# A change to a kernel

A Trainium2 kernel in raw Bass. Each change is traced through the code before it is run; then its result is given, and at the end why.

## The inputs

From the reference program:

~~~python
D_MODEL = 1024
BATCH = 1
SEQ = 256
DEPTH = 2
N_META = 16
N_HEADS = 16
N_KV_HEADS = 4
HEAD_DIM = 64
GROUP = N_HEADS // N_KV_HEADS
WINDOW = 128
BLOCK = 128
ATTN_SCALE = 1.0 / math.sqrt(HEAD_DIM)
Q_DIM = N_HEADS * HEAD_DIM
KV_DIM = N_KV_HEADS * HEAD_DIM
QKV_DIM = Q_DIM + 2 * KV_DIM
NEG_INF = -1e30
NUM_BUCKETS = 32
MAX_EXACT = NUM_BUCKETS // 2
MAX_DISTANCE = 128
RWKV_HEAD = 64
RWKV_HEADS = D_MODEL // RWKV_HEAD
D_DECAY_LORA = 64
D_AAA_LORA = 64
D_GATE_LORA = 160
GN_EPS = 64e-5
D_FF = int(round(8 * D_MODEL / 3 / 256)) * 256
N_EXPERTS = 8
TOP_K = 2
D_FF_EXPERT = 7 * D_MODEL // 2
ALPHA = (2 * DEPTH) ** 0.25
BETA = (8 * DEPTH) ** -0.25
LN_EPS = 1e-5
N_ATTN = (DEPTH + 1) // 2
N_RWKV = DEPTH // 2
kernel_name = "hybrid_swa_sink_rwkv7_moe_deepnorm"
~~~

The reference program's inputs, by name, type and shape:

~~~text
x: float32 [1, 256, 1024]
meta_tokens: float32 [16, 1024]
rel_bias: float32 [32, 16]
ln_mix_g: float32 [2, 1024]
ln_mix_b: float32 [2, 1024]
ln_ffn_g: float32 [2, 1024]
ln_ffn_b: float32 [2, 1024]
attn_w_qkv: float32 [1, 1024, 1536]
attn_b_qkv: float32 [1, 1536]
attn_sinks: float32 [1, 16]
attn_w_o: float32 [1, 1024, 1024]
rwkv_mu: float32 [1, 6, 1024]
rwkv_w0: float32 [1, 1024]
rwkv_w1: float32 [1, 1024, 64]
rwkv_w2: float32 [1, 64, 1024]
rwkv_a0: float32 [1, 1024]
rwkv_a1: float32 [1, 1024, 64]
rwkv_a2: float32 [1, 64, 1024]
rwkv_g1: float32 [1, 1024, 160]
rwkv_g2: float32 [1, 160, 1024]
rwkv_k_k: float32 [1, 1024]
rwkv_k_a: float32 [1, 1024]
rwkv_r_k: float32 [1, 16, 64]
rwkv_w_rkv: float32 [1, 3, 1024, 1024]
rwkv_lnx_g: float32 [1, 1024]
rwkv_lnx_b: float32 [1, 1024]
rwkv_w_o: float32 [1, 1024, 1024]
ffn_w_gu: float32 [1, 1024, 5632]
ffn_w_down: float32 [1, 2816, 1024]
moe_router: float32 [1, 1024, 8]
moe_w_gu: float32 [1, 8, 1024, 7168]
moe_w_down: float32 [1, 8, 3584, 1024]
~~~

## The kernel

This version passes the check below. Parts that the changes do not touch are left out, as marked.

~~~python
from contextlib import ExitStack
import numpy as np
import concourse.bass as bass
from concourse import mybir
from concourse.alu_op_type import AluOpType as ALU
F32, I32 = mybir.dt.float32, mybir.dt.int32
F32R = mybir.dt.float32r
ACT = mybir.ActivationFunctionType
AX = mybir.AxisListType
P = 128
D = 1024
KC = D // P
N_META, SEQ = 16, 256
# ... lines 14 to 36 left out
LINE = 2 * T - 1
CH = 64
N_CH = -(-T // CH)
LEVELS = [2, 4, 8, 16, 32]
VECS = ["g0", "b0", "g1", "b1", "g2", "b2", "g3", "b3", "mu_r", "mu_k", "mu_v", "mu_w", "mu_a", "mu_g",
        "w0", "a0", "k_k", "k_a", "r_k", "lnx_g", "lnx_b", "b_q"]
# ... lines 43 to 48 stand in the diff
    parts = {}
    for c in range(N_CH):
        more = ["bk"] if c < N_CH - 1 else []
# ... lines 52 to 58 stand in the diff
        parts["y", c] = halves(["y"], c), halves(["y"], c)
        for i in range(2):
            parts[f"bonus{i}", c] = [("bonus", c, i, 0)], [("bonus", c, i, 0)]
        parts["s", c] = halves(["s"], c), halves(["st0", "st"], c)
    order = [("first", 0)] + [("level", 0, i) for i in range(len(levels_of(0)))]
    for c in range(N_CH):
        state = [("x", c), ("sa", c), ("y", c)] + ([("s", c)] if c < N_CH - 1 else [])
        if c == N_CH - 1:
            state[1:1], state[3:3] = [("bonus0", c)], [("bonus1", c)]
        ahead = []
        if c + 1 < N_CH:
            ahead = [("first", c + 1)] + [("level", c + 1, i) for i in range(len(levels_of(c + 1)))]
        while state or ahead:
            if state:
                order.append(state.pop(0))
# ... lines 74 to 81 stand in the diff
    return [b for b in LEVELS if b < tokens_of(c)]
PRE = {n: i + 1 for i, n in enumerate(["omk", "restart", "starts", "scan0", "scan1", "a_em", "sums", "k_em",
                                       "root", "k", "kk0", "kk1", "kk2", "a", "kk_e1", "wc", "st"])}
PRE_A = {n: i + 1 for i, n in enumerate(["e1", "em", "square0", "square", "kk", "em_omk", "sqrt"])}
ITEMS = [(x, m) for names, ms in (("wa", (0, 1)), ("g", (0, 1, 2, 3)), ("wa", (2, 3)), ("g", (4, 5, 6, 7)),
                              ("wa", (4, 5, 6, 7))) for m in ms for x in names]
R_BANK = [0, 1, 2, 3, 2, 3, 0, 1]
GROUP = 512
GROUPS = D_FFE // GROUP
SL_GROUP = 4
CAP = 96
# ... lines 93 to 105 left out
MASKS = ["low2", "low2T", "upper_eq", "upper"] + [f"off{b}" for b in LEVELS] + ["eye64"]
def build(nc, A, OUT):
    ctx = ExitStack()
    with ctx:
        def sb(name, shape, dtype=F32):
            return ctx.enter_context(nc.sbuf_tensor(name, shape, dtype))
        def sem(name):
            return ctx.enter_context(nc.semaphore(name))
# ... lines 114 to 122 left out
        mean_head = sb("mean_head", [P, P])
        vec = sb("vec", [P, N_VEC])
        wc = sb("wc", [P, KC, N_CH])
        flag = ctx.enter_context(nc.sbuf_tensor("flag", [P, 1], I32))
        with nc.sbuf_tensor("arena", [P, ARENA], F32) as arena, nc.sbuf_tensor("spare", [P, SPARE], F32) as spare:
# ... lines 128 to 133 left out
        PS = ctx.enter_context(nc.psum_tensor("PS", [P, 8, 512], F32))
        scratch = nc.dram_tensor("bias_lines", (HEADS, 2 * LINE), F32, kind="Internal").ap()
        def carve(start, *shape, memory=arena):
            n = int(np.prod(shape))
            assert start + n <= memory.shape[1], (start, shape)
            v = memory[:, start:start + n]
            if len(shape) == 1:
                return v
            names = "abcd"[:len(shape)]
            return v.rearrange(f"p ({' '.join(names)}) -> p {' '.join(names)}", **dict(zip(names, shape)))
        masks = carve(0, len(MASKS), CH, memory=spare)
        to_head = carve(len(MASKS) * CH, KC, HEADS, memory=spare)
        from_head = carve(len(MASKS) * CH + KC * HEADS, KC, P, memory=spare)[0:HEADS]
        def columns_of(l):
            return slice(N_META if l == 3 else 0, T)
        def v_of(name, m):
            return vec[:, VCOL[name] + m:VCOL[name] + m + 1]
        def v_all(name, n=T):
            return vec[:, VCOL[name]:VCOL[name] + KC].unsqueeze(2).broadcast_to([P, KC, n])
# ... lines 153 to 182 left out
        r_ = carve(0, KC, T)
        k_ = carve(2176, KC, T)
# ... lines 185 to 189 left out
        OV = 15232
# ... lines 191 to 195 left out
        mix = [carve(OV, KC, T), carve(0, KC, T), carve(OV, KC, T)]
        mix_hi = [sq_r, rounded("mix_k_hi", 6528, [P, KC, T]), sq_r]
        mix_lo = [rounded("mix_lo", OV, [P, KC, T]), rounded("mix_k_lo", 0, [P, KC, T])]
        mix_lo.append(mix_lo[0])
# ... lines 200 to 203 left out
        e1 = carve(OV + T * KC, KC, T)
        em = cum
        slot = [carve(OV + 512 * i, KC, CH) for i in range(7)]
        um, otm, xm, sam, st, *vnat = slot
        pair = [carve(OV + 512 * (7 + 2 * i), 2, KC, CH) for i in range(6)]
        b_ra, k_ra, bk_nat = pair[0:2], pair[2:4], pair[4:6]
        mrb, ltm = [x[:, 0] for x in b_ra], [x[:, 1] for x in b_ra]
        mrk, mak = [x[:, 0] for x in k_ra], [x[:, 1] for x in k_ra]
        bnat, knat = [x[:, 0] for x in bk_nat], [x[:, 1] for x in bk_nat]
# ... lines 213 to 218 stand in the diff
        hn_hi = rounded("hn_hi", 0, [P, TT, D])
        hn_lo = rounded("hn_lo", TT * D, [P, TT, D])
        hid_hi = sb("hid_hi", [P, FTE, CAP], F32R)
        hid_lo = sb("hid_lo", [P, FTE, CAP], F32R)
        experts = sb("experts", [P, ARENA - WORK_AT - 4 * TILES * P])
        w_hi = sb("w_hi", [P, 2, TILES * P], F32R)
# ... lines 225 to 239 left out
        before = next_of(EXPERTS, EXPERTS)
# ... lines 241 to 288 left out
        mixed, xx_steps = sem("mixed"), sem("shift_steps")
        rkv_kept = sem("rkv_kept")
        l1_ps, l1_kept = sem("lora_in_psum"), sem("lora_kept")
        l2_ps, l2_kept, g_kept = sem("lora_out_in_psum"), sem("lora_wa_kept"), sem("lora_g_kept")
        r_kept = sem("r_times_decay_kept")
        rk_steps, rk_set = sem("receptance_times_key"), sem("bonus_terms_set")
# ... lines 295 to 300 stand in the diff
        yn_rounded, yn_split = sem("expert_out_rounded"), sem("expert_out_split")
        slots_ps, slots_kept = sem("slot_gates_in_psum"), sem("slot_gates_kept")
        put_ps, put_kept = sem("puts_in_psum"), sem("puts_kept")
        z_whole = sem("all_experts_added")
        s_out = sem("out_stored")
        block = ctx.enter_context(nc.Block())
        @block.sync
        def _(sp):
# ... lines 309 to 336 left out
        def _(pool):
            pool.dma_start(bv[0:1, :], A["b_v"]).then_inc(s_bv, 16)
            pool.dma_start(sinks[:, :], A["sinks"].broadcast_to([P, HEADS])).then_inc(s_sinks, 16)
# ... lines 340 to 343 left out
            pool.dma_start(mean_head[:, :], A["squares"][:, 3 * P:4 * P]).then_inc(s_const, 16)
            pool.dma_start(masks[:, :, :], A["masks"]).then_inc(s_const, 16)
# ... lines 346 to 352 left out
            for t, (q0, qn, kn) in enumerate(Q_TILES):
                for s, k0, k1 in ((0, 0, N_META), (1, N_META, kn)):
                    src = bass.AP(tensor=scratch.tensor, offset=s * LINE + T - q0 - qn + k0,
                                  ap=[[1, qn], [2 * LINE, HEADS], [1, k1 - k0]])
                    pool.dma_start(bias_of(t)[0:qn, :, k0:k1], src).then_inc(s_bias[t], 16)
            pool.wait_ge(slab_used, SL_DN + 2)
            pool.dma_start(lora1[:, :, :], A["lora1"]).then_inc(s_lora1, 16)
            pool.dma_start(w2a2, A["lora2"][:, 0, :]).then_inc(s_lora2, 16)
# ... lines 361 to 371 stand in the diff
            pool.dma_start(places, A["places"][:, 0:PASSES * CAP + P]).then_inc(s_router, 16)
            pool.dma_start(ones[:, :], A["places"][:, PASSES * CAP + P:]).then_inc(s_router, 16)
        @block.tensor
        def _(pe):
            def products(n, b, width, pieces, tokens_stay=False, before=None):
# ... lines 377 to 380 left out
                for i, (c, hi, lo, out, start, stop) in enumerate(pieces):
                    if before is not None:
                        before(i)
                    w = w_hi[:, b, width * c:width * (c + 1)]
                    mm(out, w, hi, start, False)
                    last = mm(out, w, lo, False, False)
                last.then_inc(hi_free, 1)
                pe.wait_ge(slab_taken, n + 1)
                for c, hi, lo, out, start, stop in pieces:
                    last = mm(out, w_lo[:, b, width * c:width * (c + 1)], hi, False, stop)
                last.then_inc(slab_used, 1)
            def linear(base, outs, chunks, x_hi, x_lo, ready, kept=None, before_out=0):
                for n in range(base, base + outs * chunks // TILES):
                    tiles = [divmod((n - base) * TILES + t, chunks) for t in range(TILES)]
                    def before(t):
                        m, k = tiles[t]
                        if k == 0 and kept is not None and m + before_out >= 8:
                            pe.wait_ge(kept, m + before_out - 7)
                        if m == 0:
                            pe.wait_ge(ready[0], ready[1] + k)
                    products(n, n % 2, P, [(t, x_hi(k), x_lo(k), PS[:, m, 0:T], k == 0, k == chunks - 1)
                                           for t, (m, k) in enumerate(tiles)], before=before)
# ... lines 403 to 454 left out
            def parts(u):
# ... lines 456 to 522 left out
            for i, (name, m) in enumerate(ITEMS):
                at = slice(P * m, P * (m + 1))
# ... lines 525 to 554 left out
            for i in range(3):
                for n in range(SL_RKV + 4 * i, SL_RKV + 4 * (i + 1)):
                    base = SL_RKV + 4 * i
                    def before(t):
                        m, k = divmod((n - base) * TILES + t, KC)
                        if k == 0:
                            if i == 0:
                                bank_free(len(ITEMS) + m)
                            elif i == 1:
                                pe.wait_ge(rkv_kept, m + 1)
                            elif m < 4:
                                pe.wait_ge(rkv_kept, 8 + m + 1)
                            elif m < 6:
# ... lines 568 to 580 left out
            def head_sums(square, x, wait, value, done):
                pe.wait_ge(wait, value)
                for m in range(KC):
                    mm = pe.matmul(PS[:, m, 0:T], square, x(m), start=True, stop=True)
                mm.then_inc(done, 1)
# ... lines 586 to 595 left out
            def per_head(g, b, n_out, width, *pairs, col=0):
                for m in range(4 * g, 4 * g + 4):
                    at = col + CH * (m - 4 * g)
                    for i, (lhsT, rhs) in enumerate(pairs):
                        for p in range(2):
                            mm = pe.matmul(PS[64 * p:64 * p + n_out, b + g, at:at + width],
                                           lhsT(m, p), rhs(m, p), start=i == 0, stop=i == len(pairs) - 1)
                mm.then_inc(c_pe, 1)
            def by_feature(x, c):
                return lambda m, p: x[64 * p:64 * p + 64, m, CH * c:CH * c + tokens_of(c)]
            def by_token(x, c, width):
                return lambda m, p: x[64 * p:64 * p + tokens_of(c), m, 0:width]
            def with_r_kk(x, c, g, b):
                n = tokens_of(c)
                for m in range(4 * g, 4 * g + 4):
                    out = PS[:, b + g, 2 * CH * (m % 4):2 * CH * (m % 4 + 1)].rearrange("p (k t) -> p k t", k=2)
                    for p in range(2):
                        mm = pe.matmul(out[64 * p:64 * p + n, :, 0:n], by_feature(x, c)(m, p),
                                       r_kk[64 * p:64 * p + 64, :, T * m + CH * c:T * m + CH * c + n],
                                       start=True, stop=True)
                mm.then_inc(c_pe, 1)
            def transposed(g, b, col, x, n):
                for m in range(4 * g, 4 * g + 4):
                    for p in range(2):
                        mm = pe.matmul(PS[64 * p:64 * p + n, b + g, col + CH * (m % 4):col + CH * (m % 4 + 1)],
                                       x(m, p), masks[64 * p:64 * p + 64, MASKS.index("eye64"), :],
# ... lines 622 to 632 stand in the diff
                if part == "first":
                    A, B, K, V = (by_feature(x, c) for x in (kk, a_, k_, v_))
                    for g in range(2):
                        if c:
                            dv(g, "t+", c - 1, len(levels_of(c - 1)) - 1)
                        with_r_kk(a_, c, g, 0)
                    for g in range(2):
                        with_r_kk(k_, c, g, 2)
                    for g in range(2):
                        dv(g, "b_ra", c)
                        transposed(g, 0, 256, V, n)
                        per_head(g, 0, n, n, (A, B))
                    if c < N_CH - 1:
                        for g in range(2):
                            dv(g, "k_ra", c)
                            transposed(g, 2, 0, B, n)
                            transposed(g, 2, 256, K, n).then_inc(c_pe, 1)
                elif part == "level":
                    i = level[0]
# ... lines 652 to 662 stand in the diff
                        pairs.append((by_feature(kk, c), state))
                    for g in range(2):
                        dv(g, "vnat", c)
                        if c:
                            dv(g, "st", c - 1)
                            dv(g, "y", c - 1)
                        per_head(g, 4, n, CH, *pairs)
                elif part == "sa":
                    for g in range(2):
                        dv(g, "xm", c)
                        dv(g, "t+", c, last)
                        per_head(g, 6, n, CH, (by_token(ttm[q], c, n), by_token(xm, c, CH)))
                elif part == "y":
                    pairs = [(by_token(sam, c, CH), by_token(mrb[q], c, n)),
                             (by_token(vnat[q], c, CH), by_token(mrk[q], c, n))]
                    if c:
# ... lines 679 to 684 stand in the diff
                    pe.wait_ge(rk_set, N_CH)
                    for g in range(2):
                        if i:
                            dv(0, "bonus", c, 0)
                        else:
                            dv(g, "t+", c, last)
                    for m in range(4):
                        mm = pe.matmul(PS[:, m, 0:T], same_head[:, :], z[:, 4 * i + m, :], start=True, stop=True)
                    mm.then_inc(c_pe, 1)
                else:
# ... lines 695 to 701 stand in the diff
            layer_norm(2)
            pe.wait_ge(ln_act[2], LN_READY + 7)
            pe.wait_ge(s_router, 64)
            def tokens_at(t):
                return slice(N_META + P * t, N_META + P * (t + 1))
            for t in range(TT):
# ... lines 708 to 726 left out
            def gather(o):
                pe.wait_ge(hn_split, TT * o + TT)
                for j in range(JOBS):
# ... lines 730 to 732 left out
                    for i, (rows, kept, done) in enumerate(((hn_hi, x_hi_kept, x_hi_ps), (hn_lo, x_lo_kept, x_lo_ps))):
                        if j >= 4:
                            pe.wait_ge(kept, JOBS * o + (j - 3))
                        for t in range(TT):
                            mm = pe.matmul(PS[:, 2 * (j % 4) + i, 0:HALF], rows[:, t, P * k:P * k + P],
# ... lines 738 to 754 left out
            def scatter(q, e, part):
                pe.wait_ge(yn_split, 2 * q + (part + 1))
                if part:
                    pe.wait_ge(zsum[3], 4 * q + 3)
                for m in range(4 * part, 4 * part + 4):
# ... lines 760 to 763 left out
            def expert(o, q, e):
                def hidden_transposed(g):
# ... lines 766 to 768 left out
                    elif g == 0 and e:
                        pe.wait_ge(zsum[3], 4 * q + 1)
                    elif g == 0:
# ... lines 772 to 779 left out
                for i in range(SL_EXPERT):
                    g, part = i // SL_GROUP, i % SL_GROUP
                    at = slice(CAP * e, CAP * (e + 1))
# ... lines 783 to 824 left out
        def _(act):
            def round_slab(n):
# ... lines 827 to 830 left out
                act.activation(w_hi[:, n % 2, :], ring[:, n % SLOTS, :], ACT.Copy).then_inc(hi_set, 1)
# ... lines 832 to 846 left out
            for k in range(KC):
                act.activation(sq_r[:, k, :], h[:, k, :], ACT.Copy).then_inc(h_hi_set, 1)
# ... lines 849 to 860 left out
            for t in range(3):
                n = min(P, T - P * t)
                act.activation(vn[0:n, t, :], PS[0:n, 2 + t, 0:256], ACT.Copy).then_inc(qkv_kept, 1)
# ... lines 864 to 871 left out
            def keep_out(u):
# ... lines 873 to 875 left out
                act.activation(o_hi[:, m, q0:q0 + qn], PS[:, 6 + u % 2, 0:qn], ACT.Copy).then_inc(o_kept, 1)
            exps(0)
            for u, (t, m) in enumerate(units):
# ... lines 879 to 882 left out
                full, part = kn // P, kn % P
                src = PS[:, 4:6, 0:288].rearrange("p b (i q) -> p b i q", i=3)
                if full:
                    a = act.activation(prT[:, u % 2, :, 0:full, 0:qn], src[:, :, 0:full, qn - 1::-1], ACT.Copy)
                if part:
                    a = act.activation(prT[0:part, u % 2, :, full, 0:qn], src[0:part, :, full, qn - 1::-1], ACT.Copy)
# ... lines 889 to 895 left out
            def round_hidden(f):
                act.wait_ge(gu_free, f + 3)
                act.activation(dh_hi[:, f, :], dh[:, f % 2, :], ACT.Copy).then_inc(dense_hi, 1)
# ... lines 899 to 910 left out
            def round_mix(i, ks):
                for k in ks:
                    act.wait_ge(mixed, 24 + 8 * i + k + 1)
                    act.activation(mix_hi[i][:, k, :], mix[i][:, k, :], ACT.Copy).then_inc(mix_hi_set, 1)
# ... lines 915 to 919 left out
            act.activation(hidden[64:128, 0, :], PS[64:128, 4, 0:T], ACT.Copy).then_inc(l1_kept, 1)
            for i, (name, m) in enumerate(ITEMS):
                if name == "g":
                    continue
# ... lines 924 to 928 left out
            for j in range(12):
# ... lines 930 to 932 left out
                if j < 8:
                    act.wait_ge(slab_used, n + 1)
                    for m in (2 * j % 8, 2 * j % 8 + 1):
                        act.activation((v_, k_)[j // 4][:, m, :], PS[:, m, 0:T], ACT.Copy).then_inc(rkv_kept, 1)
# ... lines 937 to 946 left out
                if j in (6, 7):
                    act.wait_ge(mixed, 48)
                    act.wait_ge(rkv_kept, 8 + 4 * (j - 5))
                    for k in range(4 * (j - 6), 4 * (j - 5)):
                        a = act.activation(z[:, k, :], k_[:, k, :], ACT.Square, scale=v_of("k_k", k))
                    a.then_inc(pre_act, 1)
                if j == 7:
                    for k in range(KC):
                        a = act.activation(kk[:, k, :], k_[:, k, :], ACT.Copy, scale=v_of("k_k", k))
                    a.then_inc(pre_act, 1)
                    act.wait_ge(pre_dve, PRE["a_em"])
                    for k in range(KC):
                        a = act.activation(em[:, k, :], em[:, k, :], ACT.Copy, scale=omk[:, k:k + 1])
                    a.then_inc(pre_act, 1)
# ... lines 961 to 968 stand in the diff
            act.wait_ge(gn_dve, 2)
            act.activation(rstd[0:HEADS, :], rstd[0:HEADS, :], ACT.Sqrt).then_inc(gn_act, 1)
            round_slab(SL_O2 + 1)
            for k in range(KC):
                act.wait_ge(gn_dve, GN_OUT + 3 * (k + 1))
                act.activation(out_hi[:, k, :], r_[:, k, 0:T], ACT.Copy).then_inc(out_hi_set, 1)
# ... lines 975 to 977 left out
            def round_rows(o):
                for t in range(TT):
                    act.wait_ge(hn_ps, TT * o + (t + 1))
                    act.activation(hn_hi[:, t, :].rearrange("p (b c) -> p b c", b=2), PS[:, 2 * t:2 * t + 2, :],
                                   ACT.Copy).then_inc(hn_hi_set, 1)
            def keep_gathered(o):
                for j in range(JOBS):
                    half, k = divmod(j, KC)
                    act.wait_ge(x_hi_ps, JOBS * o + (j + 1))
                    act.activation(x_hi[:, k, HALF * half:HALF * (half + 1)], PS[:, 2 * (j % 4), 0:HALF],
                                   ACT.Copy).then_inc(x_hi_kept, 1)
            def round_expert_slab(q, i):
# ... lines 990 to 993 left out
                act.activation(w_hi[:, n % 2, :], ring[:, n % SLOTS, :], ACT.Copy).then_inc(hi_set, 1)
            def expert(o, q, e):
                for i in range(SL_EXPERT):
# ... lines 997 to 1006 left out
                    if e == 0 and i == SL_PUT + 2:
                        act.wait_ge(put_ps, o + 1)
                        for c in range(2):
                            act.activation(put[0:CAP, 4 * c:4 * c + 4, :].rearrange("p (b e) t -> p b (e t)", b=2),
                                           PS[0:CAP, 4 + 2 * c:6 + 2 * c, :], ACT.Copy).then_inc(put_kept, 1)
                    if i % SL_GROUP == 3 and 1 <= i // SL_GROUP <= GROUPS:
                        g = i // SL_GROUP - 1
                        act.wait_ge(hidT_ps, GROUPS * q + (g + 1))
                        act.activation(hid_hi[:, 4 * g:4 * g + 4, :].rearrange("p k c -> p (k c)"),
                                       PS[:, 4 + g % 2, 0:4 * CAP], ACT.Copy).then_inc(hid_hi_set, 1)
            def round_out(q, e):
                act.wait_ge(slab_used, SL_EXPERT * q + (SL_MOE + SL_EXPERT))
                for i in range(2):
                    act.activation(yn_hi[0:CAP, GROUP * i:GROUP * (i + 1)], PS[0:CAP, 6 + i, :], ACT.Copy,
# ... lines 1021 to 1044 left out
        def _(dve):
            class Steps:
                def __init__(self, s, n=0):
                    self.s, self.n = s, n
                def step(self, ins):
                    self.n = self.n + 1
                    ins.then_inc(self.s, 1)
                    dve.wait_ge(self.s, self.n)
# ... lines 1053 to 1055 left out
            tt = lambda o, a, b, op=ALU.mult: dve.tensor_tensor(out=o, in0=a, in1=b, op=op)
# ... lines 1057 to 1062 left out
            def left(lo, x, hi, wait, value, done):
                dve.wait_ge(wait, value)
                tt(lo, x, hi.bitcast(F32), ALU.subtract).then_inc(done, 1)
            def residual(l, base, chunks):
                slabs = KC * chunks // TILES
                for n in range(slabs):
                    dve.wait_ge(slab_used, base + n + 1)
                    for m in range(KC):
                        if (chunks * (m + 1) - 1) // TILES == n:
                            dve.scalar_tensor_tensor(out=z[:, m, :], in0=h[:, m, :], scalar=ALPHA, in1=PS[:, m, 0:T],
                                                     op0=ALU.mult, op1=ALU.add).then_inc(zsum[l], 1)
# ... lines 1074 to 1144 left out
            for f in range(FT):
# ... lines 1146 to 1149 left out
                tt(gu[:, :], sg[:, :], PS[:, 2 * (f % 2), 0:T]).then_inc(dense_gate, 1)
                dve.wait_ge(dense_gate, f + 1)
                tt(dh[:, f % 2, :], gu[:, :], PS[:, 2 * (f % 2) + 1, 0:T]).then_inc(gu_free, 1)
# ... lines 1153 to 1162 left out
            def mixture(out, name, k):
                dve.scalar_tensor_tensor(out=out[:, k, :], in0=z[:, k, :], scalar=v_of(name, k),
                                         in1=h[:, k, :], op0=ALU.mult, op1=ALU.add).then_inc(mixed, 1)
# ... lines 1166 to 1193 left out
            def pre(name, ins):
                s.step(ins)
                assert s.n == PRE[name], name
            def keep_r(m):
                dve.wait_ge(pre_act, PRE_A["e1"])
                tt(r_[:, m, :], PS[:, R_BANK[m], 0:T], e1[:, m, :]).then_inc(r_kept, 1)
            pre("omk", dve.tensor_scalar(omk, vec[:, VCOL["k_a"]:VCOL["k_a"] + KC], -1.0, 1.0, ALU.mult, ALU.add))
            pre("restart", dve.memset(restart[:, :, :], 1.0))
            for c in range(N_CH):
                i = dve.memset(restart[:, :, CH * c:CH * c + 1], 0.0)
            pre("starts", i)
            for j in range(12):
# ... lines 1206 to 1214 left out
                if j in (2, 3):
                    dve.wait_ge(l2_kept, 16)
                    for k in range(4 * (j - 2), 4 * (j - 1), 2):
                        i = dve.tensor_tensor_scan(flat(cum[:, k:k + 2, :]), flat(restart), flat(cum[:, k:k + 2, :]),
                                                   0.0, ALU.mult, ALU.add)
# ... lines 1220 to 1226 left out
                if j == 6:
                    dve.wait_ge(pre_act, PRE_A["em"])
                    pre("a_em", tt(a_[:, :, :], a_[:, :, :], em[:, :, :]))
                if j == 8:
# ... lines 1231 to 1236 left out
                    for k in range(KC):
                        i = dve.scalar_tensor_tensor(out=em[:, k, :], in0=a_[:, k, :], scalar=v_of("k_a", k),
                                                     in1=em[:, k, :], op0=ALU.mult, op1=ALU.add)
# ... lines 1240 to 1242 left out
                    pre("k", tt(k_[:, :, :], k_[:, :, :], em[:, :, :]))
                if j == 9:
# ... lines 1245 to 1248 left out
                    s.mark(tt(kk[:, 0:4, :], kk[:, 0:4, :], PS[:, 4:8, 0:T]))
                    s.mark(tt(kk[:, 4:6, :], kk[:, 4:6, :], PS[:, 0:2, 0:T]))
                    parts = kk[:, 6:8, :].rearrange("p m (i t) -> p (m i) t", i=2)
                    pre("kk2", tt(parts, parts, PS[:, 4:8, T:T + T // 2]))
                    pre("a", dve.scalar_tensor_tensor(out=a_[:, :, :], in0=a_[:, :, :], scalar=-1.0, in1=kk[:, :, :],
                                                      op0=ALU.mult, op1=ALU.mult))
                    for c in range(N_CH):
                        t = CH * c + tokens_of(c)
                        i = tt(kk[:, :, CH * c + 1:t], kk[:, :, CH * c + 1:t], e1[:, :, CH * c:t - 1])
                    pre("kk_e1", i)
                    pre("wc", dve.tensor_copy(wc[:, :, 0:N_CH - 1], e1[:, :, CH - 1:CH * (N_CH - 1):CH]))
                if j > 9:
                    dve.wait_ge(slab_used, n + 1)
                    keep_r(2 * j - 16)
# ... lines 1263 to 1269 stand in the diff
                steps.append(ins)
            def begin():
                if len(steps) > 1:
                    dve.wait_ge(c_dve, len(steps) - 1)
            def mask(name, n):
                i = MASKS.index(name)
                return masks[:, i:i + 1, 0:n].broadcast_to([P, KC // 2, n])
            for part, c, *level in order:
                n, q = tokens_of(c), c % 2
                i = level[0] if level else 0
                def both(product, out, a, b=None, op=ALU.mult, width=n):
                    for g in range(2):
                        one(g, product, out, a, b, op, width)
                def one(g, product, out, a, b=None, op=ALU.mult, width=n):
                    def half(x):
                        if isinstance(x, int):
                            return PS[:, x + g, 0:256].rearrange("p (m t) -> p m t", m=4)[:, :, 0:width]
                        return x if x.shape[1] == KC // 2 else x[:, 4 * g:4 * g + 4, 0:width]
                    if product:
                        dve.wait_ge(c_pe, PT[product, c, i, g])
                    begin()
                    step(dve.tensor_copy(half(out), half(a)) if b is None else tt(half(out), half(a), half(b), op))
                if part == "first":
                    at = MASKS.index("upper_eq")
                    wide = [P, 2, KC // 2, n]
                    for x, out, b in (("b_ra", b_ra[q], 0), ("k_ra", k_ra[q], 2)):
                        for g in range(2):
                            dve.wait_ge(c_pe, PT[x, c, 0, g])
                            begin()
# ... lines 1299 to 1339 stand in the diff
            dve.wait_ge(c_dve, len(DV))
            s = Steps(gn_dve)
            y = r_[:, :, :]
            dve.wait_ge(c_pe, len(PT))
            split_slab(SL_O2)
            dve.wait_ge(gn_pe, 1)
            s.step(tt(y, y, PS[:, :, 0:T], ALU.subtract))
            dve.wait_ge(gn_pe, 2)
            s.mark(dve.tensor_scalar(rstd[0:HEADS, :], PS[0:HEADS, 0, 0:T], 1.0 / HD, GN_EPS, ALU.mult, ALU.add))
            dve.wait_ge(gn_act, 2)
            s.step(dve.reciprocal(rstd[0:HEADS, :], rstd[0:HEADS, :]))
            split_slab(SL_O2 + 1)
            dve.wait_ge(gn_pe, 3)
            assert s.n == GN_OUT
            for k in range(KC):
                yk = r_[:, k, 0:T]
                s.step(dve.scalar_tensor_tensor(out=yk, in0=yk, scalar=v_of("lnx_g", k), in1=PS[:, k, 0:T],
                                                op0=ALU.mult, op1=ALU.mult))
                s.step(dve.scalar_tensor_tensor(out=yk, in0=yk, scalar=v_of("lnx_b", k), in1=z[:, k, :],
                                                op0=ALU.add, op1=ALU.add))
                s.mark(tt(yk, yk, g_[:, k, :]))
                if k:
                    dve.wait_ge(gn_dve, s.n - 3)
                    left(out_lo[:, k - 1, :], r_[:, k - 1, 0:T], out_hi[:, k - 1, :], out_hi_set, k, out_split)
            dve.wait_ge(gn_dve, s.n)
            left(out_lo[:, KC - 1, :], r_[:, KC - 1, 0:T], out_hi[:, KC - 1, :], out_hi_set, KC, out_split)
            residual(2, SL_O2, KC)
            layer_norm(2)
            def split_expert_slab(q, i):
# ... lines 1369 to 1371 left out
                tt(w_lo[:, n % 2, :], ring[:, n % SLOTS, :], w_hi[:, n % 2, :].bitcast(F32), ALU.subtract)\
# ... lines 1373 to 1379 left out
            s.step(dve.tensor_copy(lg[:, :, :], PS[:, 6, 0:TT * EXPERTS].rearrange("p (t e) -> p t e", t=TT)))
            four = [P, TT, EXPERTS, EXPERTS]
            other, own = lg[:, :, :].unsqueeze(2).broadcast_to(four), lg[:, :, :].unsqueeze(3).broadcast_to(four)
            s.step(tt(cmp_b[:, :, :, :], other, own, ALU.is_equal))
            s.step(tt(cmp_b[:, :, :, :], cmp_b[:, :, :, :], before[:, :, :].unsqueeze(1).broadcast_to(four)))
            s.step(tt(cmp_a[:, :, :, :], other, own, ALU.is_gt))
            s.step(tt(cmp_a[:, :, :, :], cmp_a[:, :, :, :], cmp_b[:, :, :, :], ALU.add))
            s.step(dve.tensor_reduce(out=sel[:, :, :], in_=cmp_a[:, :, :, :], axis=AX.X, op=ALU.add))
            s.step(dve.tensor_scalar(sel[:, :, :], sel[:, :, :], 2.0, None, ALU.is_lt))
            assert s.n == RT_SEL
            two = [P, TT, EXPERTS]
            s.step(dve.tensor_reduce(out=top[:, :], in_=lg[:, :, :], axis=AX.X, op=ALU.max))
            s.step(tt(ex[:, :, :], lg[:, :, :], top[:, :].unsqueeze(2).broadcast_to(two), ALU.subtract))
            assert s.n == RT_EXP
            def split_rows(o):
                for t in range(TT):
                    dve.wait_ge(hn_hi_set, TT * o + (t + 1))
                    two_banks = lambda x: x.rearrange("p (b c) -> p b c", b=2)
                    tt(two_banks(hn_lo[:, t, :]), PS[:, 2 * t:2 * t + 2, :], two_banks(hn_hi[:, t, :]).bitcast(F32),
                       ALU.subtract).then_inc(hn_split, 1)
            def build_picks(first):
                four = [P, TT, EXPERTS // 2, CAP]
                for half in range(2):
                    at = slice(4 * half, 4 * half + 4)
                    tt(pick[:, :, at, :], first.unsqueeze(1).unsqueeze(1).broadcast_to(four),
                       place[:, :, at].unsqueeze(3).broadcast_to(four), ALU.is_equal).then_inc(picked, 1)
# ... lines 1406 to 1413 left out
            s.step(dve.scalar_tensor_tensor(out=place[:, :, :], in0=PS[:, 7, 0:TT * EXPERTS].rearrange("p (t e) -> p t e", t=TT),
                                            scalar=1.0, in1=sel[:, :, :], op0=ALU.add, op1=ALU.mult))
            assert s.n == RT_POS
            s.step(dve.tensor_reduce(out=most[0:1, :], in_=PS[0:1, 7, 32:32 + EXPERTS], axis=AX.X, op=ALU.max))
            s.step(dve.tensor_scalar(flag[0:1, :], most[0:1, :], CAP + 1.0, None, ALU.is_ge))
# ... lines 1419 to 1428 left out
            def keep_slot_gates(o):
                dve.wait_ge(slots_ps, o + 1)
                at = 2 * EXPERTS + 1
                dve.tensor_copy(slot_gate[0:CAP, :], PS[0:CAP, 4, 0:at * EXPERTS - EXPERTS:at]).then_inc(pads, 1)
# ... lines 1433 to 1435 left out
            def split_out(q, e):
                for i in range(2):
                    at = slice(GROUP * i, GROUP * (i + 1))
# ... lines 1439 to 1442 left out
            def add_out(q, part):
                dve.wait_ge(scattered, 2 * q + (part + 1))
                for i in range(2):
                    m = 4 * part + 2 * i
                    at = z[:, m:m + 2, N_META:T]
                    tt(at, at, PS[:, 4 + i, :].rearrange("p (m t) -> p m t", m=2), ALU.add).then_inc(zsum[3], 1)
            def expert(o, q, e):
                for i in range(SL_EXPERT):
# ... lines 1451 to 1459 left out
                    if i % SL_GROUP == 0 and 0 <= g < GROUPS:
                        dve.wait_ge(gated, GROUPS * q + (g + 1))
                        tt(gue[0:CAP, :], sge[0:CAP, :], PS[0:CAP, 2 * (g % 2), :]).then_inc(gate_used, 1)
# ... lines 1463 to 1473 left out
            dve.tensor_scalar(z[:, :, N_META:T], h[:, :, N_META:T], ALPHA, None, ALU.mult).then_inc(zsum[3], 1)
# ... lines 1475 to 1511 left out
def constants():
# ... lines 1513 to 1528 left out
    masks = np.stack([np.concatenate([m[n], m[n]], 0) for n in MASKS], 1).astype(np.float32)
    before = np.broadcast_to((np.arange(8)[None, :] < np.arange(8)[:, None]).astype(np.float32), (P, 8, 8))
# ... lines 1531 to 1543 left out
def layout(x, meta_tokens, rel_bias, ln_mix_g, ln_mix_b, ln_ffn_g, ln_ffn_b, attn_w_qkv, attn_b_qkv, attn_sinks,
# ... lines 1545 to 1547 left out
    order = head_order()
# ... lines 1549 to 1552 left out
    parts = [slabs_of(tiles_of(np.concatenate([wq, wk], 1))), v_slab, slabs_of(tiles_of(attn_w_o[0][feats])),
# ... lines 1554 to 1589 left out
~~~

## The check

Each version is built for the chip and then run in the instruction-level simulator with its race detector on. The run must end, and the outputs must be finite and agree with the reference within bounds. A version can fail by a data race, a semaphore race, a deadlock, NaN or inf, wrong values, a read of memory that it has not written, or a refusal by the build. The simulator fills memory that was never written with NaN and refuses most reads of bytes that still belong to an earlier tile. The race detector takes semaphore waits and drains, with what follows from them, as order. Queue order serves between TensorE's matmuls and transposes, except in the row-tile case below; on another engine it does not order a compute instruction's write after an earlier compute instruction's read, whatever the distance. It also counts as data races, when nothing orders them, two engines on one PSUM bank and 32-partition quadrant, reads included; two matmuls from different row tiles of one tiling mode into one bank and quadrant; and two Pool instructions in which different Q7 cores both read or both write the same 16 partitions, the cores being counted from each operand's start partition. A wait on an engine's compute instruction covers its earlier compute instructions. Most reads of SBUF or PSUM bytes last written under another tensor's name are refused, padding included.

## Change 1, to the kernel above

~~~diff
--- before.py
+++ after.py
@@ -43,6 +43,8 @@
 VCOL = {n: KC * i for i, n in enumerate(VECS)}
 VCOL["b_k"] = KC * len(VECS)
 N_VEC = KC * len(VECS) + 2
+ON_SCALAR = ("um", "bk", "xm", "sam", "y")
+ON_GPSIMD = ("otm", "ttm0", "ttm")
 def recurrence_order():
     def halves(names, c, i=0):
         return [(x, c, i, g) for x in names for g in range(2)]
@@ -52,7 +54,8 @@
         parts["first", c] = (halves(["b_ra", "k_ra", "l_v"] + more, c),
                              halves(["b_ra", "k_ra", "ttm0", "ttm", "tm0", "tm", "vnat"] + more, c))
         for i in range(len(levels_of(c))):
-            parts["level", c, i] = (halves(["u"], c, i) + [(x, c, i, g) for g in range(2) for x in ("tu", "tut")],
+            both = ("tu", "tut") if i < len(levels_of(c)) - 1 else ("tut",)
+            parts["level", c, i] = (halves(["u"], c, i) + [(x, c, i, g) for g in range(2) for x in both],
                                     halves(["otm", "um", "t+"], c, i))
         parts["x", c] = halves(["x"], c), halves(["xm"], c)
         parts["sa", c] = halves(["sa"], c), halves(["sam"], c)
@@ -74,8 +77,11 @@
             if ahead:
                 order.append(ahead.pop(0))
     pe = [x for part in order for x in parts[part][0]]
-    dve = [x for part in order for x in parts[part][1]]
-    return order, {x: n + 1 for n, x in enumerate(pe)}, {x: n + 1 for n, x in enumerate(dve)}
+    steps = [x for part in order for x in parts[part][1]]
+    counts = [{x: n + 1 for n, x in enumerate(y)} for y in
+              (pe, [x for x in steps if x[0] not in ON_SCALAR + ON_GPSIMD],
+               [x for x in steps if x[0] in ON_SCALAR], [x for x in steps if x[0] in ON_GPSIMD])]
+    return order, *counts
 def tokens_of(c):
     return min(CH, T - CH * c)
 def levels_of(c):
@@ -213,6 +219,7 @@
         r_kk = arena[:, 0:2 * 6528].rearrange("p (k x) -> p k x", k=2)
         t_both = [carve(OV + 512 * (19 + 2 * i), 2, KC, CH) for i in range(2)]
         tm, ttm = [t[:, 0] for t in t_both], [t[:, 1] for t in t_both]
+        otm = [otm, carve(OV + 512 * 23, KC, CH)]
         WORK_AT = 2 * (KC * EXPERTS + FTE) * CAP
         x_hi = sb("x_hi", [P, KC, EXPERTS * CAP], F32R)
         x_lo = sb("x_lo", [P, KC, EXPERTS * CAP], F32R)
@@ -295,6 +302,7 @@
         pads = sem("pads_cleared")
         pre_dve, pre_act, pre_pe = sem("prep_vector_steps"), sem("prep_scalar_steps"), sem("prep_sums")
         c_dve, c_pe = sem("chunk_vector_steps"), sem("chunk_products")
+        c_act, c_pool = sem("chunk_scalar_steps"), sem("chunk_gpsimd_steps")
         gn_dve, gn_act, gn_pe = sem("gn_vector_steps"), sem("gn_scalar_steps"), sem("gn_sums")
         rt_pe, rt_dve, rt_act = sem("router_products"), sem("router_vector_steps"), sem("router_scalar_steps")
         picked = sem("picks_built")
@@ -361,11 +369,39 @@
             pool.dma_start(g2[:, :, :], A["lora2"][:, 1:3, :]).then_inc(s_lora2, 16)
             pool.wait_ge(r_kept, 8)
             pool.wait_ge(pre_dve, PRE["st"])
-            for c in range(N_CH):
-                at = (slice(None), slice(None), slice(CH * c, CH * c + tokens_of(c)))
-                pool.tensor_tensor(out=z[at], in0=r_[at], in1=k_[at], op=ALU.mult).then_inc(rk_steps, 1)
-                pool.wait_ge(rk_steps, c + 1)
-                pool.tensor_tensor(out=z[at], in0=z[at], in1=v_all("r_k", tokens_of(c)), op=ALU.mult)                    .then_inc(rk_set, 1)
+            order, PT, DV, AV, PV = recurrence_order()
+            levels_done = []
+            for part, c, *level in order:
+                n, q = tokens_of(c), c % 2
+                def mask(name):
+                    i = MASKS.index(name)
+                    return masks[:, i:i + 1, 0:n].broadcast_to([P, KC // 2, n])
+                if part == "first":
+                    for g in range(2):
+                        at = (slice(None), slice(4 * g, 4 * g + 4), slice(0, n))
+                        pool.wait_ge(c_dve, DV["b_ra", c, 0, g])
+                        pool.tensor_tensor(out=ttm[q][at], in0=ltm[q][at], in1=mask("low2T"), op=ALU.mult)\
+                            .then_inc(c_pool, 1)
+                    for g in range(2):
+                        at = (slice(None), slice(4 * g, 4 * g + 4), slice(0, n))
+                        pool.wait_ge(c_pool, PV["ttm0", c, 0, g])
+                        pool.tensor_tensor(out=ttm[q][at], in0=ttm[q][at], in1=mask("eye64"), op=ALU.add)\
+                            .then_inc(c_pool, 1)
+                elif part == "level":
+                    for g in range(2):
+                        at = (slice(None), slice(4 * g, 4 * g + 4), slice(0, n))
+                        if len(levels_done) >= 2:
+                            pool.wait_ge(c_pe, PT[("u", *levels_done[-2], g)])
+                        pool.tensor_tensor(out=otm[len(levels_done) % 2][at], in0=ltm[q][at],
+                                           in1=mask(f"off{LEVELS[level[0]]}"), op=ALU.mult).then_inc(c_pool, 1)
+                    levels_done.append((c, level[0]))
+                elif part == "x" and c == 0:
+                    for i in range(N_CH):
+                        at = (slice(None), slice(None), slice(CH * i, CH * i + tokens_of(i)))
+                        pool.tensor_tensor(out=z[at], in0=r_[at], in1=k_[at], op=ALU.mult).then_inc(rk_steps, 1)
+                        pool.wait_ge(rk_steps, i + 1)
+                        pool.tensor_tensor(out=z[at], in0=z[at], in1=v_all("r_k", tokens_of(i)), op=ALU.mult)\
+                            .then_inc(rk_set, 1)
             pool.wait_ge(slab_used, SL_MOE)
             pool.dma_start(router[:, :, :], A["router"]).then_inc(s_router, 16)
             pool.dma_start(before[:, :, :], A["before"]).then_inc(s_router, 16)
@@ -622,11 +658,14 @@
                                        start=True, stop=True)
                 return mm
             state = lambda m, p: st[64 * p:64 * p + 64, m, :]
-            order, _, DV = recurrence_order()
+            order, _, DV, AV, PV = recurrence_order()
             def dv(g, name, c, i=0):
-                pe.wait_ge(c_dve, DV[name, c, i, g])
+                for s, count in ((c_dve, DV), (c_act, AV), (c_pool, PV)):
+                    if (name, c, i, g) in count:
+                        pe.wait_ge(s, count[name, c, i, g])
             pe.wait_ge(r_kept, 8)
             pe.wait_ge(pre_dve, PRE["st"])
+            levels = 0
             for part, c, *level in order:
                 n, q = tokens_of(c), c % 2
                 last = len(levels_of(c)) - 1
@@ -652,11 +691,19 @@
                     ttc = by_token(ttm[q], c, n)
                     for g in range(2):
                         dv(g, "otm", c, i)
-                        per_head(g, 0, n, n, (by_token(otm, c, n), by_token(tm[q], c, n)))
+                        if i:
+                            dv(g, "t+", c, i - 1)
+                        else:
+                            dv(g, "tm", c)
+                        per_head(g, 0, n, n, (by_token(otm[levels % 2], c, n), by_token(tm[q], c, n)))
                     for g in range(2):
+                        if i == 0:
+                            dv(g, "ttm", c)
                         dv(g, "um", c, i)
-                        per_head(g, 2, n, n, (ttc, by_token(um, c, n)))
+                        if i < last:
+                            per_head(g, 2, n, n, (ttc, by_token(um, c, n)))
                         per_head(g, 2, n, n, (by_token(um, c, n), ttc), col=256)
+                    levels = levels + 1
                 elif part == "x":
                     pairs = [(by_token(mak[q], c, n), by_token(vnat[q], c, CH))]
                     if c:
@@ -679,6 +726,8 @@
                         pairs.append((state, by_feature(r_, c)))
                     for g in range(2):
                         dv(g, "sam", c)
+                        if c < N_CH - 1:
+                            dv(g, "bk", c)
                         per_head(g, 4, 64, n, *pairs)
                 elif part[:-1] == "bonus":
                     i = int(part[-1])
@@ -695,7 +744,8 @@
                     for g in range(2):
                         per_head(g, 6, 64, CH, (by_token(bnat[q], c, CH), by_token(sam, c, CH)),
                                  (by_token(knat[q], c, CH), by_token(vnat[q], c, CH)))
-            head_sums(mean_head[:, :], lambda m: r_[:, m, :], c_dve, len(DV), gn_pe)
+            pe.wait_ge(c_dve, len(DV))
+            head_sums(mean_head[:, :], lambda m: r_[:, m, :], c_act, len(AV), gn_pe)
             head_rows(gn_act, 1, gn_pe)
             rows_to_features(gn_dve, 3, gn_pe)
             linear(SL_O2, 8, KC, lambda k: out_hi[:, k, :], lambda k: out_lo[:, k, :], (out_split, 1))
@@ -961,8 +1011,34 @@
                 if j == 8:
                     act.wait_ge(pre_dve, PRE["sums"])
                     act.activation(rstd[0:HEADS, :], rstd[0:HEADS, :], ACT.Sqrt).then_inc(pre_act, 1)
-            act.wait_ge(c_dve, len(recurrence_order()[2]))
-            act.wait_ge(c_pe, len(recurrence_order()[1]))
+            order, PT, DV, AV, PV = recurrence_order()
+            kept = 0
+            for part, c, *level in order:
+                n, q = tokens_of(c), c % 2
+                i = level[0] if level else 0
+                at = {"x": 4, "sa": 6, "y": 4, "level": 0, "first": 2}.get(part)
+                name = {"x": "x", "sa": "sa", "y": "y", "level": "u", "first": "bk"}.get(part)
+                if at is None or part == "first" and c == N_CH - 1:
+                    continue
+                if part == "y":
+                    act.wait_ge(rk_set, c + 1)
+                for g in range(2):
+                    heads = slice(4 * g, 4 * g + 4)
+                    act.wait_ge(c_pe, PT[name, c, i, g])
+                    rows = PS[:, at + g, 0:256].rearrange("p (m t) -> p m t", m=4)
+                    if part == "first":
+                        out, rows = bk_nat[q][:, :, heads, :], PS[:, 2 + g, :].rearrange("p (k m t) -> p k m t", k=2, m=4)
+                    elif part == "level":
+                        out, rows = um[:, heads, 0:n], rows[:, :, 0:n]
+                    elif part == "y":
+                        out, rows = r_[:, heads, CH * c:CH * c + n], rows[:, :, 0:n]
+                    else:
+                        out = (xm if part == "x" else sam)[:, heads, :]
+                    act.activation(out, rows, ACT.Copy).then_inc(c_act, 1)
+                    kept = kept + 1
+            assert kept == len(AV)
+            act.wait_ge(c_dve, len(DV))
+            act.wait_ge(c_pe, len(PT))
             round_slab(SL_O2)
             act.wait_ge(gn_dve, 1)
             act.activation(sq[:, :, :], r_[:, :, 0:T], ACT.Square).then_inc(gn_act, 1)
@@ -1263,7 +1339,7 @@
                     keep_r(2 * j - 15)
             dve.wait_ge(r_kept, 8)
             pre("st", dve.memset(st[:, :, :], 0.0))
-            order, PT, DV = recurrence_order()
+            order, PT, DV, AV, PV = recurrence_order()
             steps = []
             def step(ins):
                 ins.then_inc(c_dve, 1)
@@ -1299,41 +1375,26 @@
                             step(tt(out[:, :, 4 * g:4 * g + 4, 0:n],
                                     PS[:, b + g, :].rearrange("p (m k t) -> p k m t", k=2, m=4)[:, :, :, 0:n],
                                     masks[:, at:at + 2, 0:n].unsqueeze(2).broadcast_to(wide)))
-                    both(None, ttm[q], ltm[q], mask("low2T", n))
-                    both(None, ttm[q], ttm[q], mask("eye64", n), ALU.add)
                     both("l_v", tm[q], 0, mask("low2", n))
                     both(None, tm[q], tm[q], mask("eye64", n), ALU.add)
                     for g in range(2):
                         begin()
                         step(dve.tensor_copy(vnat[q][:, 4 * g:4 * g + 4, :],
                                              PS[:, g, 256:512].rearrange("p (m t) -> p m t", m=4)))
-                    if c < N_CH - 1:
-                        for g in range(2):
-                            dve.wait_ge(c_pe, PT["bk", c, 0, g])
-                            begin()
-                            step(dve.tensor_copy(bk_nat[q][:, :, 4 * g:4 * g + 4, :],
-                                                 PS[:, 2 + g, :].rearrange("p (k m t) -> p k m t", k=2, m=4)))
                 elif part == "level":
-                    both(None, otm, ltm[q], mask(f"off{LEVELS[i]}", n))
-                    both("u", um, 0)
+                    kinds = slice(0, 2) if i < len(levels_of(c)) - 1 else slice(1, 2)
                     for g in range(2):
                         dve.wait_ge(c_pe, PT["tut", c, i, g])
                         begin()
-                        t = t_both[q][:, :, 4 * g:4 * g + 4, 0:n]
-                        step(tt(t, t, PS[:, 2 + g, :].rearrange("p (k m t) -> p k m t", k=2, m=4)[:, :, :, 0:n], ALU.add))
-                elif part == "x":
-                    both("x", xm, 4, width=CH)
-                elif part == "sa":
-                    both("sa", sam, 6, width=CH)
-                elif part == "y":
-                    dve.wait_ge(rk_set, c + 1)
-                    both("y", r_[:, :, CH * c:CH * c + n], 4)
+                        t = t_both[q][:, kinds, 4 * g:4 * g + 4, 0:n]
+                        step(tt(t, t, PS[:, 2 + g, :].rearrange("p (k m t) -> p k m t", k=2, m=4)[:, kinds, :, 0:n],
+                                ALU.add))
                 elif part[:-1] == "bonus":
                     i = int(part[-1])
                     dve.wait_ge(c_pe, PT["bonus", c, i, 0])
                     begin()
                     step(tt(z[:, 4 * i:4 * i + 4, :], PS[:, 0:4, 0:T], v_[:, 4 * i:4 * i + 4, :]))
-                else:
+                elif part == "s":
                     both("s", st, st, 6, ALU.add, width=CH)
                     both(None, st, st, wc[:, :, c:c + 1].broadcast_to([P, KC, CH]), width=CH)
             assert len(steps) == len(DV)
~~~

### Trace

1. Hunks in order.
 - Names: `ON_SCALAR` and `ON_GPSIMD` split the step list by engine.
 - `parts["level"]`: the last level loses `tu`.
 - `recurrence_order` returns order, PT, DV, AV, PV.
 - `otm` becomes two buffers, the second at `OV + 512 * 23`.
 - New semaphores `c_act` and `c_pool`.
 - Pool: ttm0, ttm, otm, then z at `x` of chunk 0.
 - PE: `dv` picks the semaphore; the waits in level, y and the tail change.
 - ACT: um, bk, xm, sam, y copies out of PSUM.
 - DVE: those steps go, and t+ gets `kinds`.

2. Order and counts. T = 272, so N_CH = 5, with 64 tokens in chunks 0 to 3 and 16 in chunk 4. Levels are 5, 5, 5, 5, 3. The order starts first 0, level 0.0 to 0.4, x 0, first 1, sa 0, level 1.0, y 0, level 1.1, s 0, level 1.2 and so on. Chunk 4's state list is x, bonus0, sa, bonus1, y. PE increments per level: u0, u1, then (tu, tut) per g, or tut alone on the last level. `if i < last` drops the matching `per_head`, so PT agrees. In first 0, the DVE counts are b_ra 1,2; k_ra 3,4; tm0 5,6; tm 7,8; vnat 9,10. Pool has ttm0 1,2; ttm 3,4; otm 5,6 for level 0.0. The DVE code issues the same order.

3. Second otm. Slots 19 to 22 hold `t_both`; slot 23 covers 27008 to 27520 floats. `ARENA` and some other carved regions are left out, so the total cannot be formed; `carve` asserts it. The first Pool write follows `r_kept` 8 and `PRE["st"]`, the same gate that protects the neighbouring slots. Reuse: at level L Pool waits `PT[("u", *levels_done[-2], g)]`, the product that read the same parity at L-2. PE indexes with `levels % 2`, counted the same way. Nothing is found here.

4. Pool inputs. Are masks landed when Pool reads them? Pool waits `DV["b_ra", c, 0, g]`, and that DVE step itself reads `masks`, so the order follows. Is ltm written? The same step writes `b_ra[q]`. ttm's second op waits `PV["ttm0", ...]`. All operands are SBUF and start at partition 0, so each Q7 core keeps its own partitions. otm for g has no DVE wait of its own, but Pool already waited b_ra for both halves in first.

5. Can DVE overwrite `ltm[q]` in chunk c while Pool still reads it for chunk c-2? DVE waits `PT["b_ra", c, 0, g]`; PE issued that product after `dv(g, "otm", c-2, i)` for every level, so Pool's reads are behind it. Can Pool overwrite ttm while PE reads it for sa of c-2? sa c-2 stands before first c on PE, where matmuls complete in program order, and b_ra c is behind it. Both close.

6. t+ and ttm. DVE t+ at level 0 waits `PT["tut", c, 0, g]`, and PE waited `dv(g, "ttm", c)` before those products, so Pool's write is ordered. At the last level `kinds = slice(1, 2)` reads columns 256:512, which tut wrote, and leaves tm alone, which has no later reader. Level i > 0 waits `dv(g, "t+", c, i - 1)` before reading tm and ttm.

7. PSUM banks at the step first to level 0. In first 0, PE runs `transposed(g, 0, 256, V, n)` into bank g, columns 256:512, and `per_head(g, 0, n, n, (A, B))` into the same bank, columns 0:256. DVE reads bank g for tm0 (`both("l_v", tm[q], 0, ...)`), and last for vnat: `PS[:, g, 256:512]`. The next PE write of that bank is level 0's u: `per_head(g, 0, n, n, (by_token(otm[levels % 2], c, n), by_token(tm[q], c, n)))`. Which wait puts it after vnat? Formerly `dv(g, "otm", c, i)` was a DVE count, and otm came after vnat on DVE. Now it waits `c_pool`, and the only DVE wait beside it is `dv(g, "tm", c)`.

8. By numbers for chunk 0, g = 0: PE waits `c_pool` >= 5 and `c_dve` >= 7. vnat for g = 0 is `c_dve` 9. For g = 1 PE waits `c_pool` >= 6 and `c_dve` >= 8, while vnat for g = 1 is 10. Could the Pool wait imply vnat? Pool's chain to otm 5 contains `DV["b_ra", 0, 0, g]`, values 1 and 2, and its own `c_pool`; at level 0.0 `len(levels_done)` is 0, so there is no PE wait. Could an ACT step imply it? In first, ACT keeps bk after `PT["bk", ...]`, and PE sent those after `dv(g, "k_ra", c)`, at most 4. In any case PE first waits for ACT in this chunk at um, after the u products. Could the reverse order hold, with vnat waiting for u? vnat has only `begin()`, on `c_dve`. The two are unordered.

9. Is it a conflict although columns differ? u writes bank g columns 0:256 and vnat reads 256:512, on all 128 partitions. The Trainium skill's PSUM page says that a collision is per bank and 32-partition quadrant, disjoint columns included, with wrong data for the reader. The check counts it as a race. Pool's five operations probably make the overlap unlikely in time, but nothing orders it. Chunks 1 to 4 repeat it: between first c and level c.0 stands only sa c-1, whose waits are xm and t+ of c-1.

10. Remaining banks. Banks 2 and 3: tut at level 0 follows `dv(g, "um", c, i)`, and ACT's bk of this chunk precedes um in AV, so its read is covered; k_ra precedes tm on DVE. Banks 4 and 5: x waits vnat, and for c > 0 also st and the ACT y of c-1; y follows `dv(g, "sam", c)`, later than xm. Banks 6 and 7: sa c follows `st` of c-1 through x; s follows sam. First c waits t+ of c-1 and has um behind it already. Bonus products wait `t+` of chunk 4 and have um behind them.

11. Other buffers. um is rewritten after `PT["u", ...]`, which lies behind the previous tut on PE. bk_nat of c is written after `PT["bk", c, ...]`, behind s of c-2. s reads bk_nat after y's `dv(g, "bk", c)`. ACT's y write of r_ waits `rk_set` >= c + 1 and its own product. z is made at x of chunk 0, ahead of PE's `rk_set` >= 5. The tail waits both `c_dve` and `c_act`. No cycle appears: Pool reaches z after the level 0 masks, which need only u products up to level 0.2.

12. Weighing. The one fault found is the dropped cover of vnat's PSUM read, present in every chunk whatever the timing, since no wait implies it. The arena size is the remaining unseen item and only an assert. Forecast: the race detector reports PE's level 0 u product against DVE's vnat copy on bank 0 or 1.

Verdict before the run: it fails with a data race (chance of passing: 5 in 100).

### Result

The version failed with a data race.

~~~text
PsumBankConflict: PSUM bank conflict (core 0): PE WRITE(PS) and the earlier DVE READ(PS) both use PSUM bank 0, partitions 0-31, and nothing orders them: the earlier instruction is DVE instruction #531 and engine PE is only synchronized with DVE instructions through #529.
Prior Instruction I-23982 : DVE TensorCopy wait:S[chunk_vector_steps]>=7 out=[dt.float32@arena_set+17792:[[28800, 128], [1, 256]]] in=[dt.float32@PS_set+256:[[4096, 128], [1, 256]]]  update:S[chunk_vector_steps]++1
Current Instruction I-2969 :  PE Matmult wait:S[chunk_vector_steps]>=7 out=[dt.float32@PS_set:[[4096, 64], [1, 64]]] in=[dt.float32@arena_set+24960:[[28800, 64], [1, 64]], dt.float32@arena_set+15744:[[28800, 64], [1, 64]]] start_tensor_calc=True stop_tensor_calc=True tile_size=(64, 64) tile_position=(0, 0) 
~~~

## Trying a fix

Steps 7 to 9 found it: PE's level 0 u product in bank 0 waits `c_dve` >= 7 (tm), while the DVE TensorCopy is vnat, count 9. The line is `dv(g, "tm", c)`; waiting vnat there also covers tm, which is earlier on DVE.

~~~diff
--- before.py
+++ after.py
@@ -695,5 +695,5 @@
                             dv(g, "t+", c, i - 1)
                         else:
-                            dv(g, "tm", c)
+                            dv(g, "vnat", c)
                         per_head(g, 0, n, n, (by_token(otm[levels % 2], c, n), by_token(tm[q], c, n)))
                     for g in range(2):
~~~

In chunk 0 the waits become `c_dve` 9 and 10, so each u product follows the copy out of its own bank; later chunks get the same order. Later levels wait t+, which follows vnat. vnat needs only products sent before level 0, so no cycle arises. What remains is a fault hidden behind this one, such as something in a left-out line living under the second otm; the other bank hand-overs traced clean. Chance of passing: 87 in 100.

The patched version passed the check.

The patched version passed; it was not run on a chip. The run confirms that the one exchanged wait gives the missing order and that nothing else failed the check. The patch cures the fault. The u product of one half can no longer overlap DVE's copy out of its bank, which is the order needed. By the code, issuing and counting `vnat` between `tm0` and `tm` would likewise serve; no run tested that.

## Why change 1 failed

The deciding rule stands in the check: two engines on one PSUM bank and 32-partition quadrant need an order, reads and disjoint columns included. Before the change `otm` was a DVE step issued after `vnat`, so `dv(g, "otm", c, i)` covered the copy as well. The Trainium skill's PSUM page says that on the chip an actual overlap raises `PSUM_COLLISION` and mostly gives the reader wrong data, so a chip is exposed whenever timing makes the two meet.

The trace in hindsight. The forecast was right. Steps 7 and 8 decided it and hold. Step 9's "probably make the overlap unlikely in time" is a guess about timing that no run shows. Its repeat in chunks 1 to 4 follows from the code; the message names one pair, in chunk 0. Step 3 left the arena size open: the printed row of 28800 floats holds slot 23, which ends at 27520, and the patched version builds and passes. Step 12 counts only that size as unseen, but the assert does not show whether a left-out line keeps something else in slot 23; only the pass speaks to that. For the checker, the pass also agrees with the orders that steps 10 and 11 traced for the other banks and buffers.

To carry over. When a step moves from one engine to another, list every earlier access by the old engine that a wait on that step's count also covered, PSUM reads of the same bank at other columns included, and check that each one that still needs the order has it, from a wait or an explicit drain, or from what follows from them.
